# A change to a kernel

A Trainium2 kernel in raw Bass. Each change is traced through the code before it is run; then its result is given, and at the end why.

## The inputs

From the reference program:

~~~python
D_MODEL = 1024
BATCH = 1
SEQ = 256
DEPTH = 1
CHUNK = 64
Q_BLOCK = 128
TOKEN_BLOCK = 128
EPS = 1e-6
SB_HEADS = 8
SB_HEAD_DIM = 64
SB_WIDTH = SB_HEADS * SB_HEAD_DIM
MLA_HEADS = 8
MLA_NOPE_DIM = 64
MLA_ROPE_DIM = 32
MLA_QK_DIM = MLA_NOPE_DIM + MLA_ROPE_DIM
MLA_V_DIM = 64
MLA_Q_RANK = 384
MLA_KV_RANK = 256
MLA_WIDTH = MLA_HEADS * MLA_V_DIM
ROPE_THETA = 10000.0
MIX_WIDTH = SB_WIDTH + MLA_WIDTH
IN_SPLITS = (SB_WIDTH, 2 * SB_WIDTH, 3 * SB_WIDTH,
             3 * SB_WIDTH + MLA_Q_RANK,
             3 * SB_WIDTH + MLA_Q_RANK + MLA_KV_RANK)
IN_PROJ_WIDTH = 3 * SB_WIDTH + MLA_Q_RANK + MLA_KV_RANK + MLA_ROPE_DIM
PEER_HEADS = 8
PEER_N_KEYS = 128
PEER_N_EXPERTS = PEER_N_KEYS * PEER_N_KEYS
PEER_KEY_DIM = 256
PEER_HALF_DIM = PEER_KEY_DIM // 2
PEER_TOPK = 16
DEPTH_2 = 2
GRID_W = 64
CTX_LEN = 256
FOURIER_WIDTH = D_MODEL // 4
FOURIER_GROUPS = 4
FOURIER_GROUP_DIM = FOURIER_WIDTH // FOURIER_GROUPS
DIFF_WIDTH = D_MODEL - FOURIER_WIDTH
def setup_inputs(seed=0):
    out = dict(first_inputs(seed))
    for name, value in second_inputs(seed + 1).items():
        if name != "x":
            out[name + "_2"] = value
    return out
def setup_inputs(seed=0):
    import zlib
    import numpy as np
    out = dict(_drawn_inputs(seed))
    spreads = {}
    factors = {'cq_norm': 5.559,
     'ckv_norm': 3.715,
     'q_norm': 4.879,
     'k_norm': 4.94,
     'sb_out_norm': 4.996,
     'mla_out_norm': 5.003,
     'ffn_norm': 8.0,
     'peer_w_q': 4.932,
     'peer_sub_keys': 4.917,
     'peer_u': 5.431,
     'peer_v': 4.919,
     'mix_norm_g_2': 2.792,
     'ev_lambda_q2_2': 8.0,
     'ev_lambda_k2_2': 8.0,
     'ev_subln_g_2': 25.98,
     'od_pw1_b_2': 43.292,
     'od_dw_b_2': 34.499,
     'od_ln_g_2': 91.336,
     'od_ln_b_2': 200.0,
     'od_pw2_b_2': 156.907,
     'ada_b_2': 3.474,
     'ffn_norm_g_2': 8.0,
     'ev_lambda_q1_2': 6.025,
     'ev_lambda_k1_2': 3.77}
    for name, (base, spread) in spreads.items():
        noise = np.random.default_rng([zlib.crc32(name.encode()), seed]).standard_normal(out[name].shape)
        drawn = base * np.exp(spread * noise) if base else spread * noise
        out[name] = __import__('jax').numpy.asarray(drawn.astype(out[name].dtype))
    for name, factor in factors.items():
        out[name] = (out[name] * factor).astype(out[name].dtype)
    return out
~~~

## The kernel

This version passes the check below. Parts that the changes do not touch are left out, as marked.

~~~python
from contextlib import ExitStack
import numpy as np
import concourse.bass as bass
from concourse import mybir
ALU = mybir.AluOpType
ACT = mybir.ActivationFunctionType
F32 = mybir.dt.float32
F32R = mybir.dt.float32r
I32 = mybir.dt.int32
U32 = mybir.dt.uint32
AX = mybir.AxisListType
P = 128
T = 256
TB = T // P
D = 1024
KC = D // P
# ... lines 17 to 20 left out
ATT = 3 * P
NKEY, TOPK, PH = 128, 16, 8
J = 128
UT = J // 2
H2, VD = 6, 128
S2 = 2 * T
FF = 2816
# ... lines 28 to 34 stand in the diff
NB = 4
LAMBDA_INIT = 0.2
FF_PEEL, FF_UNROLL, FF_LOOPS = 3, 4, 4
GB = 4
# ... lines 39 to 44 left out
def plan_tiles():
# ... lines 46 to 55 left out
    for layer in range(2):
# ... lines 57 to 62 left out
        t.append(("d", layer, NF - 1))
# ... lines 64 to 68 left out
def diff_order():
    for i in range(2 * H2 + 3):
        if i < 2 * H2:
            yield "s2", i
        if 2 <= i < 2 * H2 + 2:
# ... lines 74 to 79 stand in the diff
    g += uq + [("in", 2)] + ukv + [("in", 3), ("in", 4), ("in", 5)]
    for i, new, one, two_, three, four in attention_rounds():
        if three is not None:
            g.append(("pT", three))
        if new is not None:
            g.append(("z", new))
        if one is not None:
            g.append(("t", one))
        if new is not None:
            g.append(("qkT", new))
# ... lines 90 to 107 left out
    for what, i in diff_order():
        if what == "s2":
            g += [("s2", i, 0), ("s2", i, 1)]
        else:
            g.append((what, i))
    g += [("sn", p) for p in range(3)] + [("eo", c) for c in range(4)]
# ... lines 114 to 121 stand in the diff
    return g
TILES = plan_tiles()
GROUPS = plan_groups()
TILE_NO = {name: n for n, name in enumerate(TILES)}
GROUP_NO = {name: n for n, name in enumerate(GROUPS)}
# ... lines 127 to 130 left out
BY_POOL = ("in", "pq", "u", "ek", "ev", "eq", "ef", "pw1", "a", "b")
# ... lines 132 to 142 left out
LAST_TILE |= {(k, c): TILE_NO[k, 2 * c + 1] for k, n in (("in", 9), ("pq", 8), ("pw1", 8)) for c in range(n)}
# ... lines 144 to 149 left out
        LAST_TILE["fb", _l, _f] = TILE_NO["b", _l, _f]
def bank_fills(name):
    n = GROUP_NO[name]
# ... lines 153 to 162 stand in the diff
    for name, n in table:
        out[name] = (at, at + n)
        at += n
    return out, at
def build(nc, d):
    with ExitStack() as ctx:
        def sb(name, shape, dt=F32):
            return ctx.enter_context(nc.sbuf_tensor(name, shape, dt))
        def sem(name):
            return ctx.enter_context(nc.semaphore(name))
# ... lines 173 to 189 left out
        ms = sb("ms", [P, T])
        rms = sb("rms", [P, T])
        rinv = sb("rinv", [P, T])
# ... lines 193 to 195 left out
        small = sb("small", [P, 64])
# ... lines 197 to 200 left out
        acc = [ctx.enter_context(nc.psum_tensor(f"acc{i}", [P, 512], F32)) for i in range(4)]
        def par(name):
            return prm[:, po[name][0]:po[name][1]]
        def con(name):
            return cst[:, co[name][0]:co[name][1]]
        ident, ones, iota = con("ident"), con("ones"), con("iota")
        ntri, nones, mask = con("ntri"), con("nones"), con("mask")
        def cut(spec, base=0):
            out, at = {}, base
            for name, n in spec:
                out[name] = arena[:, at:at + n]
                at += n
            assert at <= J * T, at
            return out
# ... lines 215 to 255 left out
        c2o, c2n = offsets(CONSTS2)
# ... lines 257 to 273 left out
        E01 = [a3[k].rearrange("p (b s) -> p b s", b=2) for k in ("E0", "E1")]
        aT = a3["aT"].rearrange("p (s t) -> p s t", s=4)
        oT = a3["oT"].rearrange("p (h t) -> p h t", h=H2)
# ... lines 277 to 289 stand in the diff
        low_by_pool, low_by_dve = sem("low_by_pool"), sem("low_by_dve")
        tile_used = sem("tile_used")
        h_made = sem("h_made")
# ... lines 293 to 303 left out
        act_step, dve_step = sem("act_step"), sem("dve_step")
        squares = sem("squares")
        root = sem("root")
        normed = sem("normed")
# ... lines 308 to 338 left out
        conv_sum = sem("conv_sum")
        centred = sem("centred")
        silued = sem("silued")
        final = sem("final")
        o_done, o_moved = sem("o_done"), sem("o_moved")
        mo_done, mo_moved = sem("mo_done"), sem("mo_moved")
        latent_weights = sem("latent_weights")
# ... lines 346 to 351 stand in the diff
            eng.wait_ge(tile_used, at(it, per, split_no, n + 1))
        def split_high(n, it=None, per=0):
            eng, q = nc.scalar, split_no(n)
# ... lines 355 to 358 left out
            nc.scalar.activation(wh[:, q % 2, :], ring[:, s, :], ACT.Copy).then_inc(high_ready, 1)
# ... lines 360 to 374 left out
        def full(eng, name):
            b = GROUP_NO[name] % NB
            if name in LAST_TILE:
                used(eng, LAST_TILE[name])
            else:
                eng.wait_ge(bank_full[b], bank_fills(name))
            return psr[b]
        def drains(ins, name):
            return ins.then_inc(bank_drained[GROUP_NO[name] % NB], 1)
        def drained(eng, name):
            b, u = use(GROUP_NO[name], NB)
            eng.wait_ge(bank_drained[b], u + 1)
# ... lines 387 to 409 left out
        def _(sp):
            src = {"in": d["w_in"], "wo": d["w_o"], "pq": d["w_q"],
# ... lines 412 to 414 left out
            def released(n, it=None, per=0):
                kind, c = TILES[n][0:2]
# ... lines 417 to 444 left out
            while n < len(TILES):
                kind = TILES[n][0]
# ... lines 447 to 469 left out
        def _(pe):
            mm = nc.tensor.matmul
            g_at = [0]
            def bank(name):
                assert GROUPS[g_at[0]] == name, (GROUPS[g_at[0]], name)
                b, u = use(g_at[0], NB)
                g_at[0] += 1
                if u:
                    pe.wait_ge(bank_drained[b], u)
                return psr[b]
            def fills(ins, name):
                ins.then_inc(bank_full[GROUP_NO[name] % NB], 1)
# ... lines 482 to 485 left out
            def norm(k, n, src=None):
                ps = bank(("norm", k))
                assert n == NORM_CHUNKS[k]
                for c in range(n):
                    if c % 2 == 0:
                        pe.wait_ge(squares, squares_before(k) + c // 2 + 1)
                    last = mm(ps[:, 0:T], ones, sq[:, c * T:(c + 1) * T], start=(c == 0), stop=(c == n - 1))
# ... lines 493 to 502 stand in the diff
            def split_product(n, products, starts=(), low_first=False, it=None, per=0, turn=None, weights_move=False):
                b = split_no(n) % 2
                def one(out, w, a, start=False, stop=False):
                    a, w = (w, a) if weights_move else (a, w)
                    return mm(out, w, a, start=start, stop=stop, skip_group_check=True)
                pe.wait_ge(high_ready, at(it, per, split_no, n) + 1)
                for q, (out, cols, hi, lo) in enumerate(products):
                    if turn is not None and q % 2 == 0 and q < KC:
                        pe.wait_ge(h_low, 4 * turn + q // 2 + 1)
# ... lines 512 to 524 left out
            def split_features(kind, c, groups, turn=None, chunks=(0, 1)):
                banks = [(bank(name), parts) for name, parts in groups]
                for m in chunks:
                    split_product(TILE_NO[kind, 2 * c + m],
                                  [(ps[:, m * T:(m + 1) * T], chunk(k), *parts(k)) for ps, parts in banks for k in range(KC)],
                                  range(0, KC * len(banks), KC) if m == 0 else (), turn=turn if m == 0 else None)
                return banks[0][0]
# ... lines 532 to 539 left out
            def h_parts(k):
# ... lines 541 to 558 left out
            def columns(pair):
                pe.wait_ge(rows_copied, pair + 1)
                for m in range(2):
                    n = 4 * pair + 2 * m
                    last = mm(acc[0][:, n:n + 2], rows[:, pair % 2, m * P:(m + 1) * P], con("sel"), start=True, stop=True,
                              skip_group_check=True)
# ... lines 565 to 596 left out
            pe.wait_ge(normed, 2)
            latent("uq", wuq, cqn, 3, 384)
            project_in(2)
            pe.wait_ge(normed, 3)
# ... lines 601 to 713 left out
            def expert_out(it=None, first=False):
                for j in range(KC):
# ... lines 716 to 719 left out
                    def products(act_part, weights, start=False, stop=False):
                        for tb in range(TB):
                            for half in range(2):
                                last = mm(acc[2 * tb + half][:, :], act_part[:, j, tb * P:(tb + 1) * P],
                                          weights[:, w, half * 512:(half + 1) * 512], start=start, stop=stop,
                                          skip_group_check=True)
# ... lines 726 to 811 left out
            def ffn(layer):
                per = 3 * FF_UNROLL
                def up(what, f, it, turn=None):
                    n = TILE_NO[what, layer, f]
                    b, ub = use(GROUP_NO["f" + what, layer, f], NB)
                    pe.wait_ge(bank_drained[b], at(it, 2 * FF_UNROLL, lambda g: g // NB, GROUP_NO["f" + what, layer, f]))
                    split_product(n, [(psr[b][:, 0:T], chunk(k), *h_parts(k)) for k in range(KC)], (0,), it=it, per=per, turn=turn)
                def down(f, it):
                    q = NF * layer + f
                    pe.wait_ge(fg_low, q + 1 if it is None else it * FF_UNROLL + (q + 1))
                    split_product(TILE_NO["d", layer, f],
                                  [(acc[c // 2][:, (c % 2) * T:(c % 2 + 1) * T], chunk(c), fgh[:, f % 2, :], fgl[:, f % 2, :])
                                   for c in range(KC)], range(0, KC, 2) if f == 0 else (), it=it, per=per)
                def step(f, it=None):
                    up("a", f, it, turn=(3, 5)[layer] if f == 0 else None)
                    up("b", f, it)
                    if f:
                        down(f - 1, it)
                over_ff(pe, step)
                down(NF - 1, None)
                g_at[0] += 2 * NF
# ... lines 833 to 860 stand in the diff
            assert g_at[0] == len(GROUPS)
        @block.scalar
        def _(act):
            st = Steps(act, act_step)
            A = nc.scalar.activation
            def norm(k, src, n, waits, prev=None, piece_ready=None):
                for s, v in waits:
                    if v is None:
                        drained(act, s)
                    else:
                        act.wait_ge(s, v)
                if prev is not None:
                    full(act, prev)
                for q in range((n + 1) // 2):
                    if piece_ready:
                        piece_ready(q)
                    c0, c1 = 2 * q, min(2 * q + 2, n)
                    A(sq[:, c0 * T:c1 * T], src[:, c0:c1, :], ACT.Square).then_inc(squares, 1)
            def added(n, step=1):
                return lambda q: act.wait_ge(x_added, n + step * (q + 1))
            def rootof(k):
                drained(act, ("norm", k))
                A(rms[:, :], ms[:, :], ACT.Sqrt).then_inc(root, 1)
# ... lines 884 to 892 left out
            drains(A(small[:, 2:4], ps[:, 0:2], ACT.Exp), ("lam",))
            def h_highs(k, turn):
                for q in range(4):
                    if q < 3:
                        act.wait_ge(h_made, 3 * turn + q + 1)
                    else:
                        act.wait_ge(normed, k + 1)
                    A(hh[:, 2 * q:2 * q + 2, :], h[:, 2 * q:2 * q + 2, :], ACT.Copy).then_inc(h_high, 1)
# ... lines 901 to 908 left out
            def latent_ready(what):
                for hf in range(2):
                    for tb in range(TB):
# ... lines 912 to 914 left out
                        else:
                            kv = ps[:, :].rearrange("p (h e) -> p h e", h=4)
                            A(kt[:, tb, 4 * hf:4 * hf + 4, 0:NOPE], kv[:, :, 0:NOPE], ACT.Copy).then_inc(act_step, 1)
                            st.n += 1
                            ins = A(vt[:, tb, 4 * hf:4 * hf + 4, :], kv[:, :, NOPE:2 * NOPE], ACT.Copy)
                        drains(ins, (what, tb, hf))
            def head_roots(n):
                act.wait_ge(head_ms, n + 1)
                A(small[:, 24 + 16 * n:40 + 16 * n], small[:, 8:24], ACT.Sqrt).then_inc(head_root, 1)
            def copy_rows(tiles):
                if tiles:
# ... lines 926 to 930 left out
                    A(rows[:, pair % 2, :], a[:, 0:2 * P], ACT.Copy).then_inc(rows_copied, 1)
            h_highs(0, 0)
            for c in IN_ORDER:
# ... lines 934 to 943 left out
                elif c == 7:
                    A(cq[:, 2, :], ps[:, 0:T], ACT.Copy).then_inc(act_step, 1)
                    st.n += 1
                    ins = A(ckv[:, 0, :], ps[:, T:2 * T], ACT.Copy)
                else:
                    A(ckv[:, 1, :], ps[:, 0:T], ACT.Copy).then_inc(act_step, 1)
                    st.n += 1
                    ins = A(kpe[:, :, :], ps[:, T:T + 64].rearrange("p (b n) -> p b n", b=TB), ACT.Copy)
                drains(ins, ("in", c))
# ... lines 953 to 973 left out
            for i, new, one, two_, three, four in attention_rounds():
                if two_ is not None:
# ... lines 976 to 982 left out
                    for n, (lo, hi) in enumerate(((0, P), (P, ATT))):
                        ins = A(two["E"][:, b, lo:hi], ps[:, lo:hi], ACT.Exp, scale=QKD ** -0.5,
                                bias=sm(b, 2 + n), accum_out=sm(b, 4 + n))
# ... lines 986 to 988 left out
                    drains(ins, ("s", two_))
                if three is not None:
# ... lines 991 to 993 left out
                    drains(A(two["PT"][:, three % 2, :], ps[:, 0:ATT], ACT.Copy), ("pT", three))
# ... lines 995 to 1054 left out
            for n in range(2):
                ps = full(act, ("rt", n))
                A(rT[:, 3, n * P:(n + 1) * P], ps[:, 2 * P:3 * P], ACT.Copy, scale=-1.0)
                drains(A(rT[:, 0:3, n * P:(n + 1) * P], ps[:, 0:3 * P].rearrange("p (q t) -> p q t", q=3), ACT.Copy),
# ... lines 1059 to 1062 left out
            def weigh(g_no):
# ... lines 1064 to 1067 left out
                A(row, iota, ACT.Abs, scale=-1.0, bias=rT[:, 0, t:t + 1]).then_inc(distances, 1)
                act.wait_ge(distances, g_no + 1)
                A(row, row, ACT.Relu, scale=rT[:, 3, t:t + 1], bias=rT[:, 2, t:t + 1]).then_inc(rows_by_act, 1)
# ... lines 1071 to 1079 left out
            def c_highs(j, it=None):
                a = j * T if it is None else it * (KC * T) + j * T
                part = arena[:, a:a + T] if it is None else arena[:, bass.ds(a, T)]
                A(hh[:, j % KC, :], part, ACT.Copy).then_inc(c_high, 1)
# ... lines 1084 to 1099 left out
            for half in range(2):
                A(vtok[:, half, :], acc[half][:, :], ACT.Copy).then_inc(v_by_act, 1)
            norm(6, x[:, :, :], KC, [], prev=("g", T // GB - 1), piece_ready=lambda q: drained(act, ("vt", q)))
# ... lines 1103 to 1105 left out
            for c in range(3):
                highs_after(("eq", 2 * c), ("eq", 2 * c + 1))
                ps = full(act, ("q", c))
                drains(A(qf[:, 2 * c:2 * c + 2, :], ps[:, :].rearrange("p (h t) -> p h t", h=2), ACT.Copy), ("q", c))
# ... lines 1110 to 1113 left out
            drains(A(fT[:, :, :], ps[:, :].rearrange("p (h t) -> p h t", h=2), ACT.Copy), ("f", 0))
            rootof(7)
            for tb in range(TB):
                ps = full(act, ("fy", tb))
                drains(A(Y[:, tb, :], ps[:, :], ACT.Copy), ("fy", tb))
            act.wait_ge(normed, 8)
            A(hch[:, :, :], hc, ACT.Copy).then_inc(hc_high, 1)
            ps = full(act, ("fz", 0))
            drains(A(ZT[:, :, :], ps[:, :].rearrange("p (h t) -> p h t", h=2), ACT.Copy), ("fz", 0))
            ps = full(act, ("fw", 0))
            drains(A(mix2[:, 6:8, :], ps[:, :].rearrange("p (h t) -> p h t", h=2), ACT.Copy), ("fw", 0))
            for c in range(3):
                highs_after(("ek", 2 * c), ("ek", 2 * c + 1))
                ps = full(act, ("k", c))
                drains(A(kall[:, 2 * c:2 * c + 2, T:S2], ps[:, :].rearrange("p (h t) -> p h t", h=2), ACT.Copy), ("k", c))
                ps = full(act, ("kc", c))
                drains(A(kall[:, 2 * c:2 * c + 2, 0:T], ps[:, :].rearrange("p (h t) -> p h t", h=2), ACT.Copy), ("kc", c))
            for c in range(3):
                highs_after(("ev", 2 * c), ("ev", 2 * c + 1))
                ps = full(act, ("v2", c))
                drains(A(vall[:, 2:4, c * T:(c + 1) * T], ps[:, :].rearrange("p (b n) -> p b n", b=2), ACT.Copy), ("v2", c))
                ps = full(act, ("vc", c))
                drains(A(vall[:, 0:2, c * T:(c + 1) * T], ps[:, :].rearrange("p (b n) -> p b n", b=2), ACT.Copy), ("vc", c))
            for i in range(2 * H2 + 3):
                if i < 2 * H2:
                    b = i % 2
                    act.wait_ge(neg_max2, i + 1)
                    for c in range(2):
# ... lines 1142 to 1145 left out
                        drains(A(E01[c][:, b, :], ps[:, :], ACT.Exp, scale=SBD ** -0.5,
                                 bias=sm(b, 2 + c), accum_out=sm(b, 4 + c)), ("s2", i, c))
                if 2 <= i < 2 * H2 + 2:
# ... lines 1149 to 1152 left out
                    drains(A(aT[:, :, (n % 2) * P:(n % 2 + 1) * P], ps[:, :].rearrange("p (s t) -> p s t", s=4),
                             ACT.Copy), ("aT", n))
                if i >= 3 and i % 2 == 0:
                    hd = (i - 4) // 2
                    ps = full(act, ("o2", hd))
                    drains(A(oT[:, hd, :], ps[:, 0:T], ACT.Copy), ("o2", hd))
            drained(act, ("o2", H2 - 1))
            drained(act, ("o2", H2 - 2))
            pieces = [slice(p_ * 512, (p_ + 1) * 512) for p_ in range(3)]
# ... lines 1162 to 1166 left out
            def ffn(layer):
# ... lines 1168 to 1172 left out
                def step(f, it=None):
# ... lines 1174 to 1176 left out
                    A(fs[:, f % 2, :], psr[b][:, 0:T], ACT.Silu).then_inc(bank_drained[b], 1)
# ... lines 1178 to 1182 left out
                    A(fgh[:, f % 2, :], fg[:, f % 2, :], ACT.Copy).then_inc(fg_high, 1)
# ... lines 1184 to 1186 left out
            norm(8, x[:, :, :], KC, [], prev=("norm", 7), piece_ready=lambda q: drained(act, ("eo", q)))
# ... lines 1188 to 1190 left out
            ffn(0)
            norm(9, x[:, :, :], KC, [], prev=("norm", 8), piece_ready=added(0, 2))
            first_highs("pw1", 0)
# ... lines 1194 to 1213 stand in the diff
            h_highs(11, 5)
            ffn(1)
            norm(12, x[:, :, :], KC, [], prev=("norm", 11), piece_ready=added(X_ADDS["pw2"], 2))
            rootof(12)
        @block.vector
        def _(dve):
            V = nc.vector
            st = Steps(dve, dve_step)
            TT, TS, STT = V.tensor_tensor, V.tensor_scalar, V.scalar_tensor_tensor
            def norm(k, n=D):
                ps = full(dve, ("norm", k))
                drains(TS(ms[:, :], ps[:, 0:T], 1.0 / n, EPS, ALU.mult, ALU.add), ("norm", k))
                dve.wait_ge(root, k + 1)
                st.do(V.reciprocal(rinv[:, :], rms[:, :]))
# ... lines 1228 to 1237 left out
            def modulate(src, dst, gain, shift, signal):
                n0 = st.n
                for c in range(0, KC, 2):
                    TT(dst[:, c:c + 2, :], src[:, c:c + 2, :], rinv[:, :].unsqueeze(1).broadcast_to([P, 2, T]), ALU.mult)\
                        .then_inc(dve_step, 1)
                    st.n += 1
                for c in range(KC):
                    dve.wait_ge(dve_step, n0 + c // 2 + 1)
                    ins = TS(dst[:, c, :], dst[:, c, :], gain[:, c:c + 1], shift[:, c:c + 1], ALU.mult, ALU.add)
                    quarters(dst, ins, c)
                ins.then_inc(signal, 1)
            def h_lows(turn):
                for q in range(4):
                    dve.wait_ge(h_high, 4 * turn + q + 1)
                    part = slice(2 * q, 2 * q + 2)
                    TT(hl[:, part, :], h[:, part, :], hh[:, part, :], ALU.subtract).then_inc(h_low, 1)
# ... lines 1254 to 1258 left out
            TT(small[0:64, 0:2], lam[0:64, 0:4:2], lam[0:64, 1:4:2], ALU.mult).then_inc(lam_in, 1)
# ... lines 1260 to 1292 left out
            for n, (src, gname) in enumerate(((qt, "q_norm"), (kt, "k_norm"))):
                what = ("uq", "ukv")[n]
                for tb in range(TB):
                    for hf in range(2):
                        drained(dve, (what, tb, hf))
# ... lines 1298 to 1305 left out
                TS(hm, hm, 1.0 / QKD, EPS, ALU.mult, ALU.add).then_inc(head_ms, 1)
# ... lines 1307 to 1323 left out
            for i, new, one, two_, three, four in attention_rounds():
                if two_ is not None:
# ... lines 1326 to 1328 left out
                    TT(two["pa"][:, two_ % 2, :], two["dd"][:, two_ % 2, :], mask, ALU.mult).then_inc(sb_probs, 1)
# ... lines 1330 to 1334 left out
                    TS(e[:, P:ATT], e[:, P:ATT], sm(b, 7), None, ALU.mult).then_inc(probs, 1)
                if one is not None:
                    ps = full(dve, ("t", one))
                    drained(dve, ("z", one))
                    drains(TT(two["la"][:, one % 2, :], ps[:, 0:ATT], two["dd"][:, one % 2, :], ALU.add), ("t", one))
                if new is not None:
# ... lines 1341 to 1346 left out
                    TT(two["spm"][:, b, :], sp_, mask, ALU.mult).then_inc(fails, 1)
                    drains(TT(two["dd"][:, b, :], ps[:, 0:ATT], sp_, ALU.subtract), ("z", new))
# ... lines 1349 to 1450 left out
            def c_lows(j, it=None):
# ... lines 1452 to 1454 left out
                TT(hl[:, j % KC, :], part, hh[:, j % KC, :], ALU.subtract).then_inc(c_low, 1)
# ... lines 1456 to 1470 left out
            for half in range(2):
                V.tensor_copy(vtok[:, 2 + half, :], acc[2 + half][:, :]).then_inc(v_by_dve, 1)
            for q in range(4):
                ps = full(dve, ("vt", q))
                xs = x[:, 2 * q:2 * q + 2, :]
                drains(TT(xs, ps[:, :].rearrange("p (c t) -> p c t", c=2), xs, ALU.add), ("vt", q))
# ... lines 1477 to 1483 left out
            for n in range(2):
                for c in range(3):
                    drained(dve, ("qk"[n], c))
                src = (qf, kall[:, :, T:S2])[n]
# ... lines 1488 to 1496 left out
            for i in range(2 * H2 + 1):
                if i < 2 * H2:
# ... lines 1499 to 1503 left out
                    TS(stat[:, b, 2:4], stat[:, b, 0:2], -SBD ** -0.5, None, ALU.mult).then_inc(neg_max2, 1)
# ... lines 1505 to 1515 left out
            for p_ in range(3):
                ps = full(dve, ("sn", p_))
                drains(TS(a3["osq"][:, p_ * 512:(p_ + 1) * 512], ps[:, :], 1.0 / VD, EPS, ALU.mult, ALU.add),
# ... lines 1519 to 1525 left out
            for c in range(4):
# ... lines 1527 to 1531 left out
                drains(ins, ("eo", c))
            def ffn(layer):
                per = 3 * FF_UNROLL
                def step(f, it=None):
# ... lines 1536 to 1541 left out
                    TT(fg[:, f % 2, :], psr[bb][:, 0:T], fs[:, f % 2, :], ALU.mult).then_inc(bank_drained[bb], 1)
                    q = NF * layer + f + 1
                    dve.wait_ge(bank_drained[bb], at(it, 2 * FF_UNROLL, lambda g: g // NB + 1, gb))
                    nc.vector.nop().then_inc(gated, 1)
                    dve.wait_ge(fg_high, q if it is None else it * FF_UNROLL + q)
                    TT(fgl[:, f % 2, :], fg[:, f % 2, :], fgh[:, f % 2, :], ALU.subtract).then_inc(fg_low, 1)
# ... lines 1548 to 1556 left out
            modulate(x, h, gsc[:, 2, :], mod(0, 3), normed)
# ... lines 1558 to 1561 left out
            modulate(x, h, gsc[:, 3, :], mod(1, 0), normed)
            h_lows(4)
            dve.wait_ge(padded, 1)
            pb, dw = par("pw1_b"), par("dw_w")
            def gate(c):
                ps = full(dve, ("pw1", c))
# ... lines 1568 to 1603 stand in the diff
                    f = 2 * c + m
                    ins = TS(cv2[:, f, :], ps[:, m * T:(m + 1) * T], par("pw2_b")[:, f:f + 1],
                             mod(1, 2)[:, f:f + 1], ALU.add, ALU.mult)
                drains(ins, ("pw2", c))
            for c in range(4):
                drained(dve, ("pw2", c))
                xs = x[:, 2 * c:2 * c + 2, :]
                TT(xs, xs, cv2[:, 2 * c:2 * c + 2, :], ALU.add).then_inc(x_added, 1)
            dve.wait_ge(x_added, X_ADDS["pw2"])
# ... lines 1613 to 1620 left out
        def _(pool):
# ... lines 1622 to 1644 left out
            pool.dma_start(a3["ctx"], d["ctx"]).then_inc(late_loaded, 16)
            lows(TILE_NO["eq", 0], 8)
            pool.wait_ge(hc_high, 1)
# ... lines 1648 to 1671 stand in the diff
            ffn(1)
def constants():
    f = np.float32
    p = np.arange(P)
    t = np.arange(T)
# ... lines 1677 to 1683 stand in the diff
    inv = np.power(f(10000.0), -np.arange(0, 32, 2, dtype=f) / f(32)).astype(f)
    ang = np.concatenate([(t // 64).astype(f)[:, None] * inv, (t % 64).astype(f)[:, None] * inv], 1)
    cos, sin = np.cos(ang).T, np.sin(ang).T
    c = {"cos": np.concatenate([cos] * 4), "sin": np.concatenate([-sin, sin] * 2)}
    a = 2 * np.pi * np.outer(np.arange(64), np.arange(64)) / 64
# ... lines 1689 to 1691 left out
    for n, m in (("ct", np.cos(a) / 16), ("nst", -np.sin(a) / 16)):
        c[n] = m.reshape(TB, P, T).transpose(1, 0, 2).reshape(P, TB * T)
# ... lines 1694 to 1702 left out
def kernel(**inputs):
# ... lines 1704 to 1706 left out
    w_in = np.zeros((D, 2304), np.float32)
    w_in[:, 0:2208] = a["w_in"][0]
    ev = a["ev_w_in_2"][0]
    pw1 = a["od_pw1_w_2"][0].reshape(KC, P, 2, KC, P).transpose(3, 2, 1, 0, 4)
    up = {n: np.ascontiguousarray(a[k].reshape(2, KC, P, NF, P).transpose(0, 3, 2, 1, 4)).reshape(2, NF, P, -1)
          for n, k in (("a", "ffn_w1_2"), ("b", "ffn_w3_2"))}
    lam = np.zeros((P, 4), np.float32)
# ... lines 1714 to 1719 stand in the diff
        "mla_out_norm": _columns(a["mla_out_norm"]), "ffn_norm": _columns(a["ffn_norm"]),
# ... lines 1721 to 1727 stand in the diff
        "lambdas": lam, "q_norm": np.broadcast_to(a["q_norm"], (P, QKD)),
        "k_norm": np.broadcast_to(a["k_norm"], (P, QKD)), "fw": fw,
    }
    c1, c2 = constants()
    arrays = {
        "x": _feature_major(a["x"]), "ctx": _feature_major(a["ctx_2"]).reshape(P, -1),
        "positions": np.ascontiguousarray(a["positions"].reshape(TB, P).T.astype(np.int32)),
        "consts": c1, "consts2": c2,
        "params": np.ascontiguousarray(np.concatenate([params[n] for n, _ in PARAMS], 1)),
# ... lines 1737 to 1750 left out
        "pw1": np.ascontiguousarray(pw1).reshape(2 * KC, P, -1), "pw2": _by_tiles(a["od_pw2_w_2"][0]),
# ... lines 1752 to 1759 left out
~~~

## The check

Each version is built for the chip and then run in the instruction-level simulator with its race detector on. The run must end, and the outputs must be finite and agree with the reference within bounds. A version can fail by a data race, a semaphore race, a deadlock, NaN or inf, wrong values, a read of memory that it has not written, or a refusal by the build. The simulator fills memory that was never written with NaN and refuses most reads of bytes that still belong to an earlier tile.

## Change 1, to the kernel above

~~~diff
--- before.py
+++ after.py
@@ -28,7 +28,10 @@
 NF = FF // P
 CONV = 31
 PADL = CONV // 2
-PE_CONV = (2, 3, 4)
+PE_CONV = (3, 4, 5, 6, 7)
+TAPG = -(-CONV // 4)
+REPW = T + 4 * (TAPG - 1)
+UPW = REPW + 4
 NADA = 96
 NS = 4
 SLOT = 1024
@@ -74,6 +77,13 @@
             yield "aT", i - 2
         if i >= 3 and i % 2 == 0:
             yield "o2", (i - 4) // 2
+def conv_order():
+    order = [("pw1", c) for c in range(PE_CONV[0] + 2)]
+    for c in PE_CONV[:-1]:
+        order += [("rep", c)] + ([("pw1", c + 2)] if c + 2 < KC else [])
+        if c > PE_CONV[0]:
+            order.append(("conv", c - 1))
+    return order + [("rep", PE_CONV[-1]), ("conv", PE_CONV[-2]), ("mean", 0), ("conv", PE_CONV[-1])]
 def plan_groups():
     uq, ukv = ([(what, tb, hf) for hf in range(2) for tb in range(TB)] for what in ("uq", "ukv"))
     g = [("lam",), ("norm", 0), ("in", 6), ("in", 7), ("in", 8), ("norm", 1), ("in", 0), ("norm", 2), ("in", 1)]
@@ -114,8 +124,8 @@
     g.append(("norm", 8))
     g += [(x, 0, f) for f in range(NF) for x in ("fa", "fb")]
     g.append(("norm", 9))
-    g += [("pw1", c) for c in range(8)] + [("conv", c) for c in PE_CONV]
-    g += [("mean", 0), ("norm", 10)] + [("pw2", c) for c in range(4)]
+    g += [(what, c) for what, c in conv_order() if what != "rep"]
+    g += [("norm", 10)] + [("pw2", c) for c in range(4)]
     g.append(("norm", 11))
     g += [(x, 1, f) for f in range(NF) for x in ("fa", "fb")]
     g.append(("norm", 12))
@@ -153,10 +163,10 @@
     return 1 + sum(g not in LAST_TILE for g in GROUPS[n % NB:n:NB])
 PARAMS = [("attn_norm", 8), ("cq_norm", 3), ("ckv_norm", 2), ("sb_out_norm", 4), ("mla_out_norm", 4),
           ("ffn_norm", 8), ("ada_b", 96), ("mix_norm_g", 16), ("ffn_norm_g", 16), ("subln", 1),
-          ("pw1_b", 16), ("dw_w", 8 * CONV), ("dw_b", 8), ("ln_g", 8), ("ln_b", 8), ("pw2_b", 8),
+          ("pw1_b", 16), ("dw_w", PE_CONV[0] * CONV), ("dw_p", len(PE_CONV) * TAPG * 4), ("dw_b", 8), ("ln_g", 8), ("ln_b", 8), ("pw2_b", 8),
           ("final_g", 8), ("cc", 16), ("lambdas", 4), ("q_norm", 96), ("k_norm", 96), ("fw", 128)]
 CONSTS = [("ident", 128), ("ones", 128), ("iota", 128), ("ntri", 128), ("nones", 128),
-          ("mask", ATT), ("invf", 16), ("sel", 2)]
+          ("mask", ATT), ("invf", 16), ("sel", 2), ("eye32", 32)]
 CONSTS2 = [("cos", T), ("sin", T), ("dc", 128), ("ds", 128), ("ct", 2 * T), ("nst", 2 * T)]
 def offsets(table):
     at, out = 0, {}
@@ -277,13 +287,14 @@
         mix2 = a3["mix2"].rearrange("p (c t) -> p c t", t=T)
         fs = a3["fs"].rearrange("p (b t) -> p b t", b=2)
         fg = a3["fg"].rearrange("p (b t) -> p b t", b=2)
-        a4 = cut([("up", KC * (T + 2 * PADL)), ("cv", 2048), ("cv2", 2048), ("xc", 2048), ("sig", 512),
-                  ("diag", len(PE_CONV) * CONV * P)], base=c2n + 4096)
+        a4 = cut([("up", KC * UPW), ("cv", 2048), ("cv2", 2048), ("xc", 2048), ("sig", 512),
+                  ("diag", len(PE_CONV) * TAPG * P), ("rep", 2 * 4 * REPW)], base=c2n + 4096)
         upad = a4["up"].rearrange("p (c n) -> p c n", c=KC)
         cv = a4["cv"].rearrange("p (c t) -> p c t", t=T)
         cv2 = a4["cv2"].rearrange("p (c t) -> p c t", t=T)
         xc = a4["xc"].rearrange("p (c t) -> p c t", t=T)
-        diag = a4["diag"].rearrange("p (c k n) -> p c k n", k=CONV, n=P)
+        diag = a4["diag"].rearrange("p (c k n) -> p c k n", k=TAPG, n=P)
+        rep = a4["rep"].rearrange("p (h b n) -> p h b n", h=2, b=4)
         csig = a4["sig"].rearrange("p (b t) -> p b t", b=2)
         tile_ready = [sem(f"tile_ready{i}") for i in range(NS)]
         high_ready = sem("high_ready")
@@ -346,6 +357,8 @@
         gates = sem("gates")
         padded = sem("padded")
         diagonals = sem("diagonals")
+        rep_made, rep_moved = sem("rep_made"), sem("rep_moved")
+        ln_made = sem("ln_made")
         def use(n, k):
             return n % k, n // k
         def used(eng, n, it=None, per=0):
@@ -493,10 +506,12 @@
                 fills(last, ("norm", k))
             def w8(t):
                 return t.rearrange("p (k n) -> p k n", k=KC)
-            def features(ps, kind, c, src, chunks=(0, 1)):
+            def features(ps, kind, c, src, chunks=(0, 1), ready=None):
                 for m in chunks:
                     w = w8(tile(kind, 2 * c + m))
                     for k in range(KC):
+                        if ready is not None and m == 0 and k % 2 == 0:
+                            pe.wait_ge(ready, k // 2 + 1)
                         last = mm(ps[:, m * T:(m + 1) * T], w[:, k, :], src[:, k, :],
                                   start=(k == 0), stop=(k == KC - 1))
                 return last
@@ -833,28 +848,49 @@
             norm(8, KC)
             ffn(0)
             norm(9, KC)
-            for c in range(8):
-                split_features("pw1", c, [(("pw1", c), h_parts)], turn=4 if c == 0 else None)
-            pe.wait_ge(diagonals, len(PE_CONV) * -(-CONV // 4))
-            for c in PE_CONV:
+            pe.wait_ge(diagonals, 2 * len(PE_CONV))
+            def replicas(c):
+                n = PE_CONV.index(c)
+                drained(pe, ("pw1", c))
+                for b in range(4):
+                    if n:
+                        pe.wait_ge(rep_moved, 4 * (n - 1) + b + 1)
+                    for r in range(4):
+                        last = mm(acc[b][32 * r:32 * r + 32, 0:REPW], ident[:, 32 * b:32 * b + 32],
+                                  upad[:, c, r:r + REPW], start=True, stop=True, skip_group_check=True)
+                    last.then_inc(rep_made, 1)
+            def packed_conv(c):
+                n = PE_CONV.index(c)
                 ps = bank(("conv", c))
-                drained(pe, ("pw1", c))
-                for k in range(CONV):
-                    last = mm(ps[:, 0:T], diag[:, PE_CONV.index(c), k, :], upad[:, c, k:k + T],
-                              start=(k == 0), stop=(k == CONV - 1))
+                pe.wait_ge(rep_moved, 4 * (n + 1))
+                for k in range(TAPG):
+                    for b in range(4):
+                        last = mm(ps[32 * b:32 * b + 32, 0:T], diag[:, n, k, 32 * b:32 * b + 32],
+                                  rep[:, n % 2, b, 4 * k:4 * k + T], start=(k == 0), stop=(k == TAPG - 1),
+                                  skip_group_check=True)
                 fills(last, ("conv", c))
-            ps = bank(("mean", 0))
-            pe.wait_ge(conv_sum, 1)
-            for c in PE_CONV:
-                drained(pe, ("conv", c))
-            for c in range(KC):
-                last = mm(ps[:, 0:T], ones, cv[:, c, :], start=(c == 0), stop=(c == KC - 1))
-            fills(last, ("mean", 0))
+            def mean_of(ps, chunks):
+                for c in chunks:
+                    if c in PE_CONV:
+                        drained(pe, ("conv", c))
+                    last = mm(ps[:, 0:T], ones, cv[:, c, :], start=(c == 0), stop=(c == KC - 1), skip_group_check=True)
+                return last
+            for what, c in conv_order():
+                if what == "pw1":
+                    split_features("pw1", c, [(("pw1", c), h_parts)], turn=4 if c == 0 else None)
+                elif what == "rep":
+                    replicas(c)
+                elif what == "mean":
+                    mean_ps = bank(("mean", 0))
+                    pe.wait_ge(conv_sum, 1)
+                    mean_of(mean_ps, range(KC - 1))
+                else:
+                    packed_conv(c)
+            fills(mean_of(mean_ps, (KC - 1,)), ("mean", 0))
             norm(10, KC)
-            pe.wait_ge(silued, 1)
             for c in range(4):
                 ps = bank(("pw2", c))
-                fills(features(ps, "pw2", c, cv), ("pw2", c))
+                fills(features(ps, "pw2", c, cv, ready=silued if c == 0 else None), ("pw2", c))
             norm(11, KC)
             ffn(1)
             norm(12, KC)
@@ -1194,20 +1230,32 @@
             rootof(9)
             h_highs(9, 4)
             pb = par("pw1_b")
-            for c in range(8):
+            def gate_of(c):
                 highs_after(("pw1", 2 * c), ("pw1", 2 * c + 1))
                 ps = full(act, ("pw1", c))
                 if c >= 2:
                     drained(act, ("pw1", c - 2))
                 A(csig[:, c % 2, :], ps[:, T:2 * T], ACT.Sigmoid, bias=pb[:, 2 * c + 1:2 * c + 2]).then_inc(gates, 1)
-            for c in PE_CONV:
-                ps = full(act, ("conv", c))
-                drains(A(cv[:, c, :], ps[:, 0:T], ACT.Identity, bias=par("dw_b")[:, c:c + 1]), ("conv", c))
-            act.wait_ge(centred, 1)
-            norm(10, xc[:, :, :], KC, [], prev=("norm", 9))
+            def replicas(c):
+                n = PE_CONV.index(c)
+                if n >= 2:
+                    full(act, ("conv", c - 2))
+                for b in range(4):
+                    act.wait_ge(rep_made, 4 * n + b + 1)
+                    A(rep[:, n % 2, b, :], acc[b][:, 0:REPW], ACT.Copy).then_inc(rep_moved, 1)
+            for what, c in conv_order():
+                if what == "pw1":
+                    gate_of(c)
+                elif what == "rep":
+                    replicas(c)
+                elif what == "conv":
+                    ps = full(act, ("conv", c))
+                    drains(A(cv[:, c, :], ps[:, 0:T], ACT.Identity, bias=par("dw_b")[:, c:c + 1]), ("conv", c))
+            norm(10, xc[:, :, :], KC, [], prev=("norm", 9), piece_ready=lambda q: act.wait_ge(centred, q + 1))
             rootof(10)
-            act.wait_ge(normed, 11)
-            A(cv[:, :, :], xc[:, :, :], ACT.Silu).then_inc(silued, 1)
+            for q in range(4):
+                act.wait_ge(ln_made, q + 1)
+                A(cv[:, 2 * q:2 * q + 2, :], xc[:, 2 * q:2 * q + 2, :], ACT.Silu).then_inc(silued, 1)
             norm(11, x[:, :, :], KC, [], prev=("norm", 10), piece_ready=added(X_ADDS["ffn0"]))
             first_highs("a", 1, 0)
             rootof(11)
@@ -1568,36 +1616,50 @@
                 dve.wait_ge(gates, c + 1)
                 drains(STT(out=upad[:, c, PADL:PADL + T], in0=ps[:, 0:T], scalar=pb[:, 2 * c:2 * c + 1],
                            in1=csig[:, c % 2, :], op0=ALU.add, op1=ALU.mult), ("pw1", c))
-            def convolve(chunks):
-                for c in chunks:
-                    drained(dve, ("pw1", c))
-                    TS(cv[:, c, :], upad[:, c, 0:T], dw[:, c * CONV:c * CONV + 1], par("dw_b")[:, c:c + 1],
-                       ALU.mult, ALU.add).then_inc(dve_step, 1)
+            chunks = range(PE_CONV[0])
+            def convolve(k0, k1):
                 n = len(chunks)
-                with dve.Fori(1, CONV) as k:
+                with dve.Fori(k0, k1) as k:
                     for i, c in enumerate(chunks):
-                        dve.wait_ge(dve_step, k * n + (st.n + i - n + 1))
+                        dve.wait_ge(dve_step, k * n + (st.n + i - k0 * n - n + 1))
                         STT(out=cv[:, c, :], in0=upad[:, c, bass.ds(k, T)], scalar=dw[:, bass.ds(k + c * CONV, 1)],
                             in1=cv[:, c, :], op0=ALU.mult, op1=ALU.add).then_inc(dve_step, 1)
-                st.n += CONV * n
-            for c in range(4):
+                st.n += (k1 - k0) * n
+            for c in chunks:
                 gate(c)
-            convolve((0, 1))
-            for c in range(4, KC):
-                gate(c)
-            convolve((5, 6, 7))
+            for c in chunks:
+                drained(dve, ("pw1", c))
+                TS(cv[:, c, :], upad[:, c, 0:T], dw[:, c * CONV:c * CONV + 1], par("dw_b")[:, c:c + 1],
+                   ALU.mult, ALU.add).then_inc(dve_step, 1)
+            st.n += len(chunks)
+            taps = [1] + [4 * (i + 1) for i in range(len(PE_CONV))] + [CONV]
+            for i, (k0, k1) in enumerate(zip(taps, taps[1:])):
+                convolve(k0, k1)
+                if i < len(PE_CONV):
+                    gate(PE_CONV[i])
             dve.wait_ge(dve_step, st.n)
-            for c in PE_CONV:
-                drained(dve, ("conv", c))
-            V.tensor_copy(small[:, 7:8], small[:, 6:7]).then_inc(conv_sum, 1)
+            nc.vector.nop().then_inc(conv_sum, 1)
             ps = full(dve, ("mean", 0))
             drains(TS(ms[:, :], ps[:, 0:T], 1.0 / D, None, ALU.mult), ("mean", 0))
             drained(dve, ("mean", 0))
-            TT(xc[:, :, :], cv[:, :, :], ms[:, :].unsqueeze(1).broadcast_to([P, KC, T]), ALU.subtract)\
-                .then_inc(centred, 1)
-            dve.wait_ge(centred, 1)
+            for c in range(0, KC, 2):
+                TT(xc[:, c:c + 2, :], cv[:, c:c + 2, :], ms[:, :].unsqueeze(1).broadcast_to([P, 2, T]), ALU.subtract)\
+                    .then_inc(centred, 1)
+            dve.wait_ge(centred, 4)
             norm(10)
-            modulate(xc, xc, par("ln_g"), par("ln_b"), normed)
+            n0 = st.n
+            st.n += 4
+            def scaled(q):
+                TT(xc[:, 2 * q:2 * q + 2, :], xc[:, 2 * q:2 * q + 2, :], rinv[:, :].unsqueeze(1).broadcast_to([P, 2, T]),
+                   ALU.mult).then_inc(dve_step, 1)
+            scaled(0)
+            for q in range(4):
+                if q < 3:
+                    scaled(q + 1)
+                dve.wait_ge(dve_step, n0 + q + 1)
+                for c in (2 * q, 2 * q + 1):
+                    ins = TS(xc[:, c, :], xc[:, c, :], par("ln_g")[:, c:c + 1], par("ln_b")[:, c:c + 1], ALU.mult, ALU.add)
+                ins.then_inc(ln_made, 1)
             for c in range(4):
                 ps = full(dve, ("pw2", c))
                 for m in range(2):
@@ -1648,24 +1710,26 @@
             nc.gpsimd.tensor_tensor(hcl[:, :, :], hc, hch[:, :, :], ALU.subtract).then_inc(hc_low, 1)
             lows(TILE_NO["ek", 0], 12)
             drained(pool, ("eo", 3))
-            dw = par("dw_w").rearrange("p (c k) -> p c k", c=KC)
-            pieces = [(i, k, min(k + 4, CONV)) for i in range(len(PE_CONV)) for k in range(0, CONV, 4)]
+            dw = par("dw_p").rearrange("p (c n) -> p c n", c=len(PE_CONV))
+            pieces = [(i, k) for i in range(len(PE_CONV)) for k in range(2)]
+            half = TAPG * 4 // 2
             def diagonal(n):
                 for _ in range(min(n, len(pieces))):
-                    i, k0, k1 = pieces.pop(0)
+                    i, k = pieces.pop(0)
                     nc.gpsimd.tensor_tensor(
-                        diag[:, i, k0:k1, :], ident.unsqueeze(1).broadcast_to([P, k1 - k0, P]),
-                        dw[:, PE_CONV[i], k0:k1].unsqueeze(2).broadcast_to([P, k1 - k0, P]),
+                        diag[:, i, k * TAPG // 2:(k + 1) * TAPG // 2, :].rearrange("p k (b n) -> p (k b) n", n=32),
+                        con("eye32").unsqueeze(1).broadcast_to([P, half, 32]),
+                        dw[:, i, k * half:(k + 1) * half].unsqueeze(2).broadcast_to([P, half, 32]),
                         ALU.mult).then_inc(diagonals, 1)
             def ffn(layer):
                 def step(f, it=None):
                     for what in ("a", "b"):
                         split_low(nc.gpsimd, TILE_NO[what, layer, f], it, 3 * FF_UNROLL)
                     if layer == 0 and it is None:
-                        diagonal(3)
+                        diagonal(1)
                 over_ff(pool, step)
             nc.gpsimd.memset(a4["up"], 0.0).then_inc(padded, 1)
-            diagonal(6)
+            diagonal(4)
             ffn(0)
             assert not pieces
             lows(TILE_NO["pw1", 0], 16)
@@ -1677,7 +1741,7 @@
     c = {"ident": np.eye(P), "ones": np.ones((P, P)), "iota": np.broadcast_to(p, (P, P)),
          "ntri": -(p[:, None] > p[None, :]).astype(f), "nones": -np.ones((P, P)),
          "mask": np.concatenate([p[:, None] < t[None, :], (p[:, None] + P) < t[None, P:]], 1),
-         "sel": p[:, None] % 32 == np.arange(2)}
+         "sel": p[:, None] % 32 == np.arange(2), "eye32": p[:, None] % 32 == np.arange(32)}
     inv = f(1.0) / np.power(f(10000.0), np.arange(16, dtype=f) * f(2.0 / 32))
     c["invf"] = np.broadcast_to(inv.astype(f), (P, 16))
     c1 = np.concatenate([np.asarray(c[n], f) for n, _ in CONSTS], 1)
@@ -1714,6 +1778,8 @@
     for n, k in enumerate(("q1", "k1", "q2", "k2")):
         lam[0:64, n] = a[f"ev_lambda_{k}_2"][0]
     fw = a["ev_fourier_w_2"][0].reshape(2, 2, 64, 64).transpose(1, 2, 0, 3).reshape(P, P)
+    dw = np.zeros((4 * TAPG, KC, P), np.float32)
+    dw[:CONV] = a["od_dw_w_2"][0].reshape(CONV, KC, P)
     params = {
         "attn_norm": _columns(a["attn_norm"]), "cq_norm": _columns(a["cq_norm"]),
         "ckv_norm": _columns(a["ckv_norm"]), "sb_out_norm": _columns(a["sb_out_norm"]),
@@ -1721,7 +1787,8 @@
         "ada_b": _columns(a["ada_b_2"]), "mix_norm_g": _columns(a["mix_norm_g_2"]),
         "ffn_norm_g": _columns(a["ffn_norm_g_2"]), "subln": _columns(a["ev_subln_g_2"]),
         "pw1_b": a["od_pw1_b_2"].reshape(2, KC, P).transpose(2, 1, 0).reshape(P, 16),
-        "dw_w": a["od_dw_w_2"][0].reshape(CONV, KC, P).transpose(2, 1, 0).reshape(P, KC * CONV),
+        "dw_w": dw[:CONV, 0:PE_CONV[0]].transpose(2, 1, 0).reshape(P, -1),
+        "dw_p": np.ascontiguousarray(dw[:, PE_CONV[0]:].reshape(TAPG, 4, len(PE_CONV), 4, 32).transpose(1, 4, 2, 0, 3)).reshape(P, -1),
         "dw_b": _columns(a["od_dw_b_2"]), "ln_g": _columns(a["od_ln_g_2"]), "ln_b": _columns(a["od_ln_b_2"]),
         "pw2_b": _columns(a["od_pw2_b_2"]), "final_g": _columns(a["final_g_2"]),
         "cc": np.stack([a["c_2"][0], a["c_ctx_2"]], 1).reshape(KC, P, 2).transpose(1, 0, 2).reshape(P, 16),
~~~

### Trace

1. The hunks in order, without judgement:
- Constants: `PE_CONV` becomes (3..7), TAPG = 8, REPW = 256+28 = 284, UPW = 288.
- `conv_order` and `plan_groups`: a new order of bank groups pw1, conv and mean.
- Tables: `dw_w` shrinks to 93 columns, `dw_p` takes 160, `eye32` is new.
- Arena `a4`: `up`, `diag`, `rep`.
- Semaphores: `rep_made`, `rep_moved`, `ln_made` are new.
- PE: `features(ready=)`, `replicas` into acc[0..3], `packed_conv`, and a mean split in two.
- ACT: gates, replica copies and conv drains in conv_order; norm 10 by pieces; Silu by quarters.
- DVE: one convolve over chunks 0..2, interleaved with gates; `conv_sum` on a nop; the norm-10 scaling open-coded with `ln_made` in place of `modulate(..., normed)`.
- Pool: ten diagonal pieces. Host: `eye32`, `dw_w`, `dw_p`.

2. Group order. `conv_order` gives pw1 0-4, rep3, pw1 5, rep4, pw1 6, conv3, rep5, pw1 7, conv4, rep6, conv5, rep7, conv6, mean, conv7. GROUPS drops the reps and keeps that order, and PE calls `bank` in the same order, so the assert holds. Relative numbers: conv3 is 7, pw1 7 is 8, conv4 is 9, mean is 12, conv7 is 13. Mean and conv7 sit in neighbouring banks, so conv7's `start` cannot clear the mean's bits while the mean is open.

3. Does `replicas` stay in bounds? The furthest read is `upad[:, c, 3:287]` of 288 columns. The memset covers all of `a4["up"]`, and the gate writes 15..270. The outputs are acc[b] partitions 32r..32r+31, column starts 0, 32, 64 and 96, which the Trainium skill's TensorE page allows. Each r is its own quadrant, and the PSUM page says `first_mm` clears only the bank × quadrants written. 284 columns fit in a bank. Legal.

4. Is the arithmetic of the packed convolution right? Partition 32r+m of rep[b] holds channel 32b+m shifted by r. With column 4k+t the product takes tap 4k+r. The host array is reshaped to (k, r, c, b, m) and transposed to (r, m, c, k, b), which matches `dw_p` read as [p, c, 4k+b]. `eye32` picks m equal to the output column. The diagonal view `(k b) n` has 4·4 = 16 rows of 32, and `half` = 16. The padded tap 31 has weight zero. It agrees.

5. Diagonals: 5·2 = 10 pieces. Pool makes 4, then one per peeled step. 22 steps less the 16 in loops leaves 6, so 10 are made and PE waits for 10. Arena: old diag was 11904 columns; new diag plus rep is 5120+2272 = 7392, with `up` 16 larger, so the total shrinks. What else occupies those 16 columns is decided in lines left out.

6. Can the conv section stall? PE rep3 waits `drained pw1 3`, which DVE gives after `gates` 4 and convolve(1,4). ACT reaches rep3 after gate_of(4), which needs only pw1 2 drained. PE rep5 waits rep_moved up to 8 from rep4; ACT copies rep4 before gate_of(6). ACT rep5 waits full conv3, already issued by PE. rep7 (n = 4) waits full conv5, which precedes it on PE. packed_conv(7) waits rep_moved 20 = 5·4. No cycle here.

7. DVE counts. taps = [1,4,8,12,16,20,31], six runs with gates 3..7 after the first five. At k = k0 the wait is st.n+i-2, the i-th of the last three increments; at k0+1 it rises by 3. In the last run k = 30 waits the results of k = 29. After each run st.n rises by 3·(k1-k0), so the count stays true. The nop for `conv_sum` follows `dve.wait_ge(dve_step, st.n)`, so every convolve result has completed first; a nop's own increment would not show that, per the PSUM page.

8. Mean and centring. PE waits conv_sum 1, then the drains of conv3..6, and conv7 before its last chunk. DVE subtracts in four pieces; ACT waits centred 1..4 per square. `wait centred 4` guards the rewrite of ms in norm(10). Scaling: `scaled(q)` raises dve_step to n0+q+1, and each pair of TS waits for it. ln_made reaches 4, silued reaches 4, and `features` waits k//2+1 = 1..4 only for m = 0. Sound.

9. The removed lines carried increments too. The old `modulate(xc, xc, par("ln_g"), par("ln_b"), normed)` ended with `ins.then_inc(signal, 1)`, giving one increment of `normed`. Its waiter `act.wait_ge(normed, 11)` was also removed. Does any later wait count on that increment? The unchanged ACT line `h_highs(11, 5)` runs, at q == 3, `act.wait_ge(normed, k + 1)`, which is `normed` ≥ 12.

10. Counting `normed`: norm 7 is followed by a wait for 8, h_highs(9,4) waits for 10, and the old norm 10 waited for 11. So one increment belongs to each norm up to norm 11. In the new code norms 0..9 give 10, norm 10 gives none, and norm 11 brings it to 11. The replacement signals only `dve_step` in `scaled` and then `ins.then_inc(ln_made, 1)`; `nc.vector.nop()` signals conv_sum. No printed new line increments `normed`. The DVE lines for norm 11 are left out but lie outside the diff, and supplied exactly the twelfth before.

11. Could norm 12 supply it? It follows ffn(1). ACT stands at the wait before `ffn(1)`, the fourth `h_high` of turn 5 is never issued, and DVE's lows for that quarter wait for h_high 24. PE's ffn(1) needs all chunks of h, so x never reaches norm 12. The circle is closed on every schedule.

12. Weighing: the replicas, tap packing and bank order close by the lines above. The lost `normed` increment leaves ACT waiting for 12 with 11 available. The forecast is a hang before ffn(1), reached without any earlier fault found.

Verdict before the run: it deadlocks (chance of passing: 4 in 100).

### Result

The version deadlocked.

~~~text
DeadlockException: Deadlock detected!
simulate(): machine quiescent with 31 timeline(s) still parked — deadlock:
  core 0 I-10632: parked on SemWait { wait: SyncWait { sync_type: semaphore, id: 134, ant_name: Some("normed"), wait_mode: sem_ge_imm, wait_value: Some(12), wait_reg: None }, receive_overhead_ns: 8 }
  core 0 I-12865: parked on SemWait { wait: SyncWait { sync_type: semaphore, id: 109, ant_name: Some("h_high"), wait_mode: sem_ge_imm, wait_value: Some(24), wait_reg: None }, receive_overhead_ns: 7 }
  core 0 I-13558: parked on SemWait { wait: SyncWait { sync_type: semaphore, id: 104, ant_name: Some("high_ready"), wait_mode: sem_ge_imm, wait_value: Some(395), wait_reg: None }, receive_overhead_ns: 8 }
  core 0 I-695: parked on SemWait { wait: SyncWait { sync_type: semaphore, id: 105, ant_name: Some("low_by_pool"), wait_mode: sem_ge_imm, wait_value: Some(245), wait_reg: None }, receive_overhead_ns: 0 }
  core 0 I-7798: parked on SemWait { wait: SyncWait { sync_type: semaphore, id: 110, ant_name: Some("h_low"), wait_mode: sem_ge_imm, wait_value: Some(24), wait_reg: None }, receive_overhead_ns: 29 }
[cut]
~~~

## Trying a fix

Steps 9 to 11 found it: I-10632 is `act.wait_ge(normed, k + 1)` at 12 with 11 reachable. A repair can supply norm 10's increment after its eight scalings; waiting for `ln_made` 4 first keeps its meaning and every later count. The message is cut.

~~~diff
--- before.py
+++ after.py
@@ -1661,4 +1661,6 @@
                     ins = TS(xc[:, c, :], xc[:, c, :], par("ln_g")[:, c:c + 1], par("ln_b")[:, c:c + 1], ALU.mult, ALU.add)
                 ins.then_inc(ln_made, 1)
+            dve.wait_ge(ln_made, 4)
+            nc.vector.nop().then_inc(normed, 1)
             for c in range(4):
                 ps = full(dve, ("pw2", c))
~~~

Norms 0 to 11 then give twelve increments, so ACT issues the last `h_high` of turn 5 and `ffn(1)` can start. The new wait needs only four increments that the Vector engine has already issued, so it adds no circle. The nop's increment follows ACT's earlier wait for 10, through `root`. The remaining risk is wrong values in the convolution, norm 10 or the arena, or a race from `ffn(1)` on, which the deadlock hid; steps 3 to 8 make that modest. Chance of passing: 85 in 100.

The patched version passed the check.

The run confirms that the missing increment of `normed` was the one fault the check saw; the patched version was not run on a chip. The patch cures it, and all of the change stays. The new wait gives up no overlap: `full(dve, ("pw2", c))` at c = 0 already needs every `silued`, hence `ln_made` 4. The nop could therefore also stand directly after that line, at c = 0 only. No run tested the wait apart from the nop.

## Why change 1 failed

The deciding rule comes from the code: a cumulative wait needs every increment it counts, and `normed` counts one for each of norms 0 to 11. Before the change, `modulate(xc, xc, par("ln_g"), par("ln_b"), normed)` gave norm 10's increment and so protected the wait in `h_highs(11, 5)`.

A chip would hang too (not run): the Trainium skill's page on debugging hangs names unsatisfiable semaphore waits as a cause.

The trace in hindsight. The forecast before the run was right. Steps 9 to 11 decided it, and they hold: the message prints the waits on `normed`, `h_high` and `h_low` that they imply. Recounted and agreeing: group numbers 7 to 13, diagonal pieces 4+6 = 10, 5120+2272 = 7392 columns, `rep_moved` 20 and `up` 16 columns larger. Step 10 rested on the left-out norm 11 line, which the patched version's pass supports. The doubts closed in steps 2 to 8 are supported by that pass as far as the simulator goes; the 16 columns of `up` in step 5 rested on left-out lines.

To carry over. When a helper call that signals a cumulative semaphore is open-coded with a new semaphore, recount every later absolute wait on the old one, including those in unchanged code.
